# A change to a kernel

A Trainium2 kernel in Tile. Each change is traced through the code before it is run; then its result is given, and at the end why.

## The inputs

From the reference program:

~~~python
D_MODEL = 1024
BATCH = 1
SEQ = 256
DEPTH = 1
N_MEM = 256
NORM_EPS = 1e-6
NEG_INF = -1e30
MIX_WIDTH = D_MODEL
MOBA_WIDTH = MIX_WIDTH // 2
RET_WIDTH = MIX_WIDTH - MOBA_WIDTH
MOBA_HEAD_DIM = 64
MOBA_HEADS = MOBA_WIDTH // MOBA_HEAD_DIM
MOBA_BLOCK = 256
MOBA_TOPK = 3
MOBA_Q_BLOCK = 32
ROPE_THETA = 500000.0
ROPE_DIM = MOBA_HEAD_DIM // 4
RET_HEADS = 4
RET_V_DIM = RET_WIDTH // RET_HEADS
RET_QK_DIM = RET_V_DIM // 2
RET_CHUNK = 128
RET_THETA = 10000.0
CROSS_HEADS = 4
CROSS_HEAD_DIM = D_MODEL // CROSS_HEADS
D_FF = -(-8 * D_MODEL // (3 * 256)) * 256
W_MQ = MOBA_WIDTH
W_MK = MOBA_WIDTH
W_MV = MOBA_WIDTH
W_RQ = RET_HEADS * RET_QK_DIM
W_RK = RET_HEADS * RET_QK_DIM
W_RV = RET_WIDTH
W_RG = RET_WIDTH
IN_PROJ_WIDTH = W_MQ + W_MK + W_MV + W_RQ + W_RK + W_RV + W_RG
kernel_name = "hymba_moba_retnet_sandwich_layer"
_drawn_inputs = setup_inputs
def setup_inputs(seed: int = 0) -> dict:
    key = jax.random.key(seed)
    ks = jax.random.split(key, 16)
    def w(k, shape, fan_in):
        return jax.random.normal(k, shape, jnp.float32) * (fan_in ** -0.5)
    def gain(k):
        return 1.0 + 0.05 * jax.random.normal(k, (DEPTH, D_MODEL), jnp.float32)
    return {
        "x": jax.random.normal(ks[0], (BATCH, SEQ, D_MODEL), jnp.float32),
        "mem": jax.random.normal(ks[1], (BATCH, N_MEM, D_MODEL), jnp.float32),
        "g_pre_mix": gain(ks[2]),
        "w_in": w(ks[3], (DEPTH, D_MODEL, IN_PROJ_WIDTH), D_MODEL),
        "w_out": w(ks[4], (DEPTH, MIX_WIDTH, D_MODEL), MIX_WIDTH),
        "g_post_mix": gain(ks[5]),
        "g_pre_cross": gain(ks[6]),
        "g_mem": gain(ks[7]),
        "w_cq": w(ks[8], (DEPTH, D_MODEL, D_MODEL), D_MODEL),
        "w_ckv": w(ks[9], (DEPTH, D_MODEL, 2 * D_MODEL), D_MODEL),
        "w_co": w(ks[10], (DEPTH, D_MODEL, D_MODEL), D_MODEL),
        "g_post_cross": gain(ks[11]),
        "g_pre_ffn": gain(ks[12]),
        "w_gate_up": w(ks[13], (DEPTH, D_MODEL, 2 * D_FF), D_MODEL),
        "w_down": w(ks[14], (DEPTH, D_FF, D_MODEL), D_FF),
        "g_post_ffn": gain(ks[15]),
    }
def setup_inputs(seed=0):
    import zlib
    import numpy as np
    out = dict(_drawn_inputs(seed))
    spreads = {}
    factors = {}
    for name, (base, spread) in spreads.items():
        noise = np.random.default_rng([zlib.crc32(name.encode()), seed]).standard_normal(out[name].shape)
        drawn = base * np.exp(spread * noise) if base else spread * noise
        out[name] = __import__('jax').numpy.asarray(drawn.astype(out[name].dtype))
    for name, factor in factors.items():
        out[name] = (out[name] * factor).astype(out[name].dtype)
    return out
~~~

## The kernel

This version passes the check below. Parts that the changes do not touch are left out, as marked.

~~~python
from contextlib import ExitStack
import concourse.bass as bass
import concourse.tile as tile
from concourse import mybir
from concourse._compat import with_exitstack
F32 = mybir.dt.float32
F32R = mybir.dt.float32r
BF16 = mybir.dt.bfloat16
AF = mybir.ActivationFunctionType
ALU = mybir.AluOpType
AX = mybir.AxisListType
P = 128
D = 1024
EPS = 1e-6
# ... lines 15 to 22 stand in the diff
ON_CHIP = (3, 4, 2, 1)
# ... lines 24 to 30 stand in the diff
ROW_TILES = tuple(int(what[1:]) for what in USE if what[0] == "r")
ROWS_AT = FFN_Q
SEVEN_AT = ROWS_AT + 2 * len(ROW_TILES)
DOWN_AT = SEVEN_AT + 8 * len(SEVEN)
WAIT = {
    "cpb0": 2, "cpb1": 1, "cpv0": 7, "cpv1": 1, "cu0": 3, "cu1": 4, "ex_c0": 2, "ex_c1": 1, "ex_m00": 0,
    "ex_m10": 0, "ex_m11": 5, "f0_0": 8, "f0_1": 5, "g_add": 1, "g_silu": 5, "gate0": 3, "gate1": 6,
    "gp1": 5, "gp2": 0, "k_add": 0, "k_hl": 3, "lag": 2, "ret": 9, "low": 6, "mq": 0, "mb": 0, "mrow": 4, "ms": 21, "mst": 5,
# ... lines 39 to 42 left out
    "xs": 11, "fg0": 4, "fg1": 0, "xw_cross0": 4, "xw_cross1": 3, "xw_mix0": 4, "xw_mix1": 0,
# ... lines 44 to 48 left out
def tile_hybrid_layer(
    ctx: ExitStack,
# ... lines 51 to 55 left out
    gpost: bass.AP,
    consts: bass.AP,
    weights: bass.AP,
    out: bass.AP,
):
# ... lines 61 to 68 stand in the diff
    pt4 = ctx.enter_context(tc.tile_pool(name="pt4", bufs=3))
    actp = ctx.enter_context(tc.tile_pool(name="actp", bufs=1))
    sm = ctx.enter_context(tc.tile_pool(name="sm", bufs=12))
    psS = ctx.enter_context(tc.tile_pool(name="psS", bufs=1, space=bass.MemoryType.PSUM))
    psB = ctx.enter_context(tc.tile_pool(name="psB", bufs=1, space=bass.MemoryType.PSUM))
    psC = ctx.enter_context(tc.tile_pool(name="psC", bufs=1, space=bass.MemoryType.PSUM))
    def tok(t):
        return slice(t * P, (t + 1) * P)
    def tmp2k(name):
        return t2k.tile([P, 512], F32, tag="t2k", name=name)
# ... lines 79 to 81 left out
    def accS(name, slot=None):
# ... lines 83 to 86 left out
    def accB(name, slot=None):
# ... lines 88 to 100 left out
    x_sb = cpool.tile([P, 2, D], F32, tag="x", name="x_sb")
    junk = cpool.tile([P, D], BF16, tag="junk", name="junk")
# ... lines 103 to 108 left out
    T = {}
    rstd = {}
    emitted = set()
    def need(*keys):
        missing = [k for k in keys if k not in emitted]
        assert not missing, missing
# ... lines 115 to 175 stand in the diff
            if plus is not None:
                nc.vector.tensor_tensor(out=raw, in0=raw, in1=sums[(g, plus)][:, part, :], op=ALU.add)
            if more is not None:
# ... lines 179 to 186 stand in the diff
            nc.vector.tensor_scalar(v[:, :n], ss0, EPS, None, op0=ALU.add)
        else:
            nc.vector.tensor_scalar(v[:, :n], ss0, ss1, EPS, op0=ALU.add, op1=ALU.add)
        r = cpool.tile([P, 8], F32, tag=f"r_{key}", name=f"r_{key}")
        nc.gpsimd.tensor_tensor(out=r[:, :n], in0=v[:, :n], in1=mhalf[:, :n], op=ALU.pow)
        rstd[key] = r
        return r
    def mean_square(dst, src, n):
        nc.scalar.activation(junk[:, :n], src, AF.Square, scale=1.0 / 32.0, accum_out=dst)
    def gain_split(name, g, src, k):
        dst, cols = T[name], slice(0, 256)
        emitted.update(((name, k, 0), (name, k, 1)))
        nc.scalar.activation(dst[:, 0, k, cols], src, AF.Copy, scale=gp[:, g, k:k + 1])
        nc.vector.scalar_tensor_tensor(dst[:, 1, k, cols], src, gp[:, g, k:k + 1], dst[:, 0, k, cols].bitcast(F32),
                                       op0=ALU.mult, op1=ALU.subtract)
    def split4(name, k0, t, c, n=4):
        dst = T[name][:, 0] if name == "fT" else T[name]
        nc.scalar.activation(dst[:, 0, k0:k0 + n, tok(t)], c[:, :n, :], AF.Copy)
        nc.vector.tensor_tensor(out=dst[:, 1, k0:k0 + n, tok(t)], in0=c[:, :n, :],
                                in1=dst[:, 0, k0:k0 + n, tok(t)].bitcast(F32), op=ALU.subtract)
        emitted.update((name, k, t) for k in range(k0, k0 + n))
    def evac(dst, acc, r):
        nc.scalar.activation(dst, acc, AF.Copy, scale=r)
    def row_rms(key):
# ... lines 211 to 214 left out
        nc.scalar.activation(T[f"R_{key}"], c[:, 0:2, :].rearrange("p t k -> p (t k)"), AF.Copy)
    active = []
    step_no = [0]
    resumed = [0]
    def spawn(gen, wait=0):
        active.append([step_no[0] + wait, gen])
    def run_side():
        for item in list(active):
            while item[0] <= step_no[0]:
                resumed[0] += 1
                try:
                    item[0] = step_no[0] + next(item[1])
                except StopIteration:
                    active.remove(item)
                    break
    def moba_qk(kind, t, acc):
        nat = tmp2k(f"nat_{kind}{t}")
        evac(nat, acc, rstd[f"x{t}"][:, 0:1])
        v = nat.rearrange("p (h d) -> p h d", h=8)
        tmp = tmp2k(f"rt_{kind}{t}")
# ... lines 235 to 242 left out
        nc.vector.tensor_tensor(out=v[:, :, 0:16], in0=rc, in1=rt, op=ALU.add)
        yield WAIT[f"rope_{kind}{t}"]
        c = accC(f"c_{kind}{t}")
        for j in range(4):
            nc.tensor.transpose(c[:, j, :], nat[:, j * P:(j + 1) * P], ident)
        nc.scalar.activation(T[f"{kind}T"][:, :, tok(t)], c, AF.Copy)
        emitted.add(f"{kind}{t}")
    def softmax_unit(key, n, keys, scale, fill, row=None, finish=None, after=None):
        hn = n // 2
        s = T.get(f"s_{key}") or [accS(f"s_{key}{b}") for b in range(2)]
# ... lines 253 to 255 left out
        sums = small(f"sum_{key}")
        rs = small(f"rs_{key}")
        p = p4.tile([P, D], F32, tag="p4", name=f"p_{key}")
# ... lines 259 to 292 left out
    def masked_banks(t, g):
# ... lines 294 to 297 left out
        one, two = [s.rearrange("p (h k) -> p h k", k=keys) for s in T[f"s_m{t}{g}"]]
# ... lines 299 to 301 left out
    def moba_unit(t, g, after=None):
# ... lines 303 to 343 left out
    def ret_qk(t, acc):
# ... lines 345 to 360 left out
        nc.scalar.activation(T["rkT"][:, :, tok(t)], c[:, 2:4, :], AF.Copy)
        emitted.add(f"rqk{t}")
    def ret_scores():
        need("rqk0", "rqk1")
        for kb in range(2):
# ... lines 366 to 368 left out
            for j in range(2):
                for e in range(2):
                    rows = slice(64 * e, 64 * e + 64)
                    nc.tensor.matmul(s[e][:, j * n:(j + 1) * n], T["rkT"][rows, j, tok(kb)],
                                     T["rqT"][rows, j, kb * P:256], start=True, stop=True)
            for e in range(2):
                if kb == 0 or e == 0:
                    buf = tmp2k(f"ra{kb}{e}")
# ... lines 377 to 382 left out
    def ret_out(t):
        need("rv0", f"rv{t}")
        o = accS(f"ro{t}")
        v = T["rv"]
        for h in range(4):
            dst = o[:, h * P:(h + 1) * P]
            nc.tensor.matmul(dst, T[f"ra0{h % 2}"][:, h // 2, tok(t)], v[:, 0, h * P:(h + 1) * P], start=True, stop=(t == 0),
                             skip_group_check=True)
            if t == 1:
                nc.tensor.matmul(dst, T[f"ra1{h % 2}"][:, h // 2, :], v[:, 1, h * P:(h + 1) * P], start=False, stop=True,
# ... lines 393 to 398 left out
        on = tmp2k(f"on{t}")
# ... lines 400 to 404 left out
    def ret_gate(t, acc):
        sg = tmp2k(f"rsg{t}")
        nc.scalar.activation(sg, acc, AF.Silu, scale=rstd[f"x{t}"][:, 0:1])
        on = T[f"ron{t}"]
# ... lines 409 to 415 left out
    sums_x = {}
    def load_gpost(i, wait=0):
        if wait:
            yield wait
        g = cpool.tile([P, D], F32, tag="gpost", name=f"gpost{i}")
        nc.sync.dma_start(g, gpost[i:i + 1, :].to_broadcast([P, D]))
        T["gpost"] = g
        yield 0
    def post_half(stage, t, half, acc):
        key = f"{stage}{t}"
        if key not in posts:
# ... lines 427 to 429 left out
        cg[half] = tmp2k(f"cg_{key}{half}")
        nc.vector.tensor_tensor(out=cg[half], in0=acc, in1=T["gpost"][:, half * 512:(half + 1) * 512], op=ALU.mult)
    def post_add(stage, t):
        ss, cg = posts.pop(f"{stage}{t}")
        r = inv_rms(f"p_{stage}{t}", ss[:, 0:1], ss[:, 1:2])
        for half in range(2):
            xs = x_sb[:, t, half * 512:(half + 1) * 512]
            nc.vector.scalar_tensor_tensor(xs, cg[half], r[:, 0:1], xs, op0=ALU.mult, op1=ALU.add)
    def post_and_pre(stage, t, g, dst_name, key):
        post_add(stage, t)
        yield WAIT[f"xa_{stage}{t}"]
        ss = small(f"ssx_{stage}{t}")
# ... lines 442 to 453 stand in the diff
                k = half * 4 + j
                nc.tensor.transpose(a[:, j * P:(j + 1) * P], src[:, k * P:(k + 1) * P], ident)
            for j in range(4):
                k = half * 4 + j
                nc.scalar.activation(dst[:, 0, k, tok(t)], a[:, j * P:(j + 1) * P], AF.Copy, scale=gp[:, g, k:k + 1])
            for j in range(4):
                k = half * 4 + j
# ... lines 461 to 467 stand in the diff
        if stage == "cross" and t == 1 and SEVEN:
            spawn(token_sums(), WAIT["ts"])
    def keep_tokens(t, half, g, a):
        for j in range(4):
            k = half * 4 + j
            if k % 2 == 0 and t == 0:
                sums_x[k // 2] = tmp2k(f"xs{k // 2}")
            nc.scalar.activation(sums_x[k // 2][:, (k % 2) * 256 + t * P:(k % 2) * 256 + t * P + P],
                                 a[:, j * P:(j + 1) * P], AF.Copy, scale=gp[:, g, k:k + 1])
        emitted.add(("xs", half, t))
        yield 0
    def tri(dst, a, b, start, stop):
        nc.tensor.matmul(dst, a[0], b[0], start=start, stop=False, skip_group_check=True)
        nc.tensor.matmul(dst, a[0], b[1], start=False, stop=False, skip_group_check=True)
        nc.tensor.matmul(dst, a[1], b[0], start=False, stop=stop, skip_group_check=True)
    def hi_lo(hi, lo, src):
        nc.scalar.activation(hi, src, AF.Copy)
        nc.vector.tensor_tensor(out=lo, in0=src, in1=hi.bitcast(F32), op=ALU.subtract)
    def half_tiles(name):
        return [pt4.tile([P, 4, 256], F32R, tag="pt4", name=f"{name}{i}") for i in range(2)]
    def cross_unit(t):
        def fill(s):
            qh, ql, kh, kl = T["cqh"], T["cql"], T["ckh"], T["ckl"]
            for h in range(4):
                for kk in range(2):
                    k = 2 * h + kk
                    tri(s[h // 2][:, (h % 2) * 256:(h % 2 + 1) * 256],
                        (qh[:, k, tok(t)], ql[k // 4][:, k % 4, tok(t)]), (kh[:, k, :], kl[:, k, :]), kk == 0, kk == 1)
                if h == 1:
                    yield WAIT[f"sc_c{t}"]
            emitted.add(f"cs{t}")
        def finish(b, src):
            if "pth" not in T:
                need("cs0", "cs1")
                T["pth"] = actp.tile([P, 8, 256], F32R, tag="ret", name="pth")
                T["ptl"] = half_tiles("ptl")
            hi_lo(T["pth"][:, 4 * b:4 * b + 4, tok(t)], T["ptl"][b][:, :, tok(t)], src)
            emitted.add(f"pc{t}{b}")
        return softmax_unit(f"c{t}", 4, 256, 0.0625, fill, rstd[f"x1{t}"], finish)
    def cross_pv(hp):
        need(f"pc0{hp}", f"pc1{hp}")
        for pair in range(2):
            a = accS(f"co{hp}{pair}").rearrange("p (j q) -> p j q", j=2)
            k0 = 4 * hp + 2 * pair
            h = k0 // 2
            for i in range(2):
                n = slice((k0 + i) * P, (k0 + i + 1) * P)
                for mb in range(2):
                    tri(a[:, i, :], (T["cvh"][:, mb, n], T["cvl"][:, mb, n]),
                        (T["pth"][:, 2 * h + mb, :], T["ptl"][hp][:, 2 * pair + mb, :]), mb == 0, mb == 1)
            hi_lo(T["oT"][:, 0, k0:k0 + 2, :], T["oT"][:, 1, k0:k0 + 2, :], a)
            emitted.update(("oT", k0 + i, t) for i in range(2) for t in range(2))
            if pair == 0:
                yield WAIT[f"cpb{hp}"]
    def ffn_gate_T(i, acc):
        buf = tmp2k(f"sg{i}")
        T[f"sg{i}"] = buf
        sg = buf[:, 0:256]
        nc.scalar.activation(sg, acc[:, 256:512], AF.Copy)
        yield WAIT["g_add"]
        nc.vector.tensor_tensor(out=sg, in0=acc[:, 0:256], in1=sg, op=ALU.add)
        yield WAIT["g_silu"]
        nc.scalar.activation(sg, sg, AF.Silu)
        emitted.add(f"sg{i}")
    def ffn_up_T(i, acc):
        buf = T.pop(f"sg{i}")
        f = buf[:, 256:512]
        nc.scalar.activation(f, acc[:, 256:512], AF.Copy)
        yield WAIT["u_add"]
        nc.vector.tensor_tensor(out=f, in0=acc[:, 0:256], in1=f, op=ALU.add)
        yield WAIT["u_mul"]
        need(f"sg{i}")
# ... lines 540 to 543 left out
        dst = T["f5"] if i >= 20 else T["fT"][:, (i // 4) % 2]
        hi_lo(dst[:, 0, i % 4, :], dst[:, 1, i % 4, :], f)
        emitted.update(("fT", i, t) for t in range(2))
        if i < 20:
            emitted.difference_update(("fT", i - 8, t) for t in range(2))
    def token_sums():
# ... lines 550 to 558 stand in the diff
                                    op=ALU.subtract)
            nc.vector.tensor_tensor(out=c[:, 256:384], in0=c[:, 128:256], in1=x[:, 0:P], op=ALU.subtract)
            nc.vector.tensor_tensor(out=c[:, 384:512], in0=c[:, 256:384], in1=x[:, 256:384], op=ALU.add)
            yield WAIT["ts0"]
            hi_lo(T["comb"][i][:, 0].rearrange("p c m -> p (c m)"), T["comb"][i][:, 1].rearrange("p c m -> p (c m)"), c)
            emitted.add(f"comb{i}")
            yield WAIT["ts1"]
    def token_operand(m, i):
        plain_k = {1: (2 * i, 0), 2: (2 * i + 1, 0), 4: (2 * i + 1, 1)}
        if m in plain_k:
            k, t = plain_k[m]
            return T["x2T"][:, 0, k, tok(t)], T["x2T"][:, 1, k, tok(t)]
        need(f"comb{i}")
        c = {7: 0, 5: 1, 6: 2, 3: 3}[m]
        return T["comb"][i][:, 0, c, :], T["comb"][i][:, 1, c, :]
    def f_store(g, t, f):
# ... lines 575 to 577 left out
        dst = T["fT"][:, g % 2]
        nc.scalar.activation(dst[:, 0, :, tok(t)], c, AF.Copy)
        nc.vector.tensor_tensor(out=dst[:, 1, :, tok(t)], in0=c, in1=dst[:, 0, :, tok(t)].bitcast(F32), op=ALU.subtract)
        emitted.update(("fT", 4 * g + i, t) for i in range(4))
        emitted.difference_update(("fT", 4 * g - 8 + i, t) for i in range(4))
    parts = {}
    def seven_done(g, m, acc):
        if m == 1:
            accs[(g, "Z")] = home_bank(g, "Z")
            nc.scalar.activation(accs[(g, "Z")], acc, AF.Copy)
        elif m in (5, 6):
            parts[(g, m)] = tmp2k(f"s{m}_{g}")
            nc.scalar.activation(parts[(g, m)], acc, AF.Copy)
        elif m == 2:
            parts[(g, 1)] = tmp2k(f"s1_{g}")
            nc.scalar.activation(parts[(g, 1)], acc, AF.Silu)
            emitted.add(("silu", g))
        elif m == 3:
            need(("silu", g))
            f = parts[(g, 6)]
            nc.vector.tensor_tensor(out=f, in0=acc, in1=f, op=ALU.subtract)
            nc.vector.tensor_tensor(out=f, in0=f, in1=parts[(g, 1)], op=ALU.mult)
            yield WAIT["s_t0"]
            f_store(g, 0, f)
        elif m == 7:
            nc.vector.tensor_tensor(out=parts[(g, 5)], in0=parts[(g, 5)], in1=acc, op=ALU.subtract)
        else:
            sg = tmp2k(f"sg1_{g}")
            nc.scalar.activation(sg, acc, AF.Silu)
            yield WAIT["s_mul"]
            nc.vector.tensor_tensor(out=sg, in0=parts[(g, 5)], in1=sg, op=ALU.mult)
# ... lines 609 to 611 left out
    def final(t, n):
        nc.sync.dma_start(out[tok(t), n], x_sb[:, t, n])
    def in_done(chunk, t, acc):
# ... lines 615 to 623 left out
        elif chunk == 3:
            evac(T["rv"][:, t, :], acc, rstd[f"x{t}"][:, 0:1])
            emitted.add(f"rv{t}")
# ... lines 627 to 631 left out
        else:
            evac(T["mv"][:, t, :], acc, rstd[f"x{t}"][:, 0:1])
            emitted.add(f"mv{t}")
# ... lines 635 to 674 left out
    def co_done(c, t, acc):
        post_half("cross", t, c, acc)
        if c == 1:
            spawn(post_and_pre("cross", t, 3, "x2T", "x2"))
            if t == 1:
                spawn(load_gpost(2, WAIT["gp2"]))
    def down_done(half, acc):
# ... lines 682 to 684 left out
        ss, cg = posts.pop("ffn0")
        mean_square(ss[:, 1:2], acc, 512)
        r = inv_rms("p_ffn0", ss[:, 0:1], ss[:, 1:2])
        cg[1] = tmp2k("cg_ffn01")
        nc.vector.tensor_tensor(out=cg[1], in0=acc, in1=T["gpost"][:, 512:1024], op=ALU.mult)
        for h in range(2):
            xs = x_sb[:, 0, h * 512:(h + 1) * 512]
            nc.vector.scalar_tensor_tensor(xs, cg[h], r[:, 0:1], xs, op0=ALU.mult, op1=ALU.add)
        for a, b in zip(FIRST_OUT, FIRST_OUT[1:]):
            final(0, slice(a, b))
    ends = []
    def last_done(a, b, src):
        if not ends:
            T["cg"] = p4.tile([P, D], F32, tag="p4", name="cg_ffn1")
            T["ss"] = small("ss_ffn1")
        ends.append(a)
# ... lines 701 to 705 left out
        if n == 2:
            T["ss_sum"] = small("ss_sum")
            nc.vector.tensor_tensor(out=T["ss_sum"][:, 0:1], in0=ss[:, 0:1], in1=ss[:, 1:2], op=ALU.add)
        if n == 3:
            for a, b in zip(LAST_OUT, LAST_OUT[1:]):
                xs = x_sb[:, 1, a:b]
                nc.vector.scalar_tensor_tensor(xs, cg[:, a:b], r[:, 0:1], xs, op0=ALU.mult, op1=ALU.add)
                final(1, slice(a, b))
    steps = []
    nq = [0]
    def col_steps(order, tiles, done, st, skip=0):
        count, seen = {}, {}
        for c, _ in order:
            count[c] = count.get(c, 0) + 1
        base = nq[0]
        nq[0] += len(order)
        seqs = [(i, t) for ts in tiles for i in range(len(order)) for t in ts]
        for i, t in seqs:
            c, kp = order[i]
            s = seen.get((c, t), 0)
# ... lines 726 to 728 left out
            steps.append(("col", base + i, t, st, kp, (c, t), s == 0, s + 1 == count[c], done))
    def row_steps(tiles, done, st):
        for i in tiles:
            for half in range(2):
                steps.append(("row", nq[0], half, st, i, done))
            nq[0] += 1
# ... lines 735 to 742 left out
    early = [(c, kp) for kp in range(4) for c in (0, 1)]
    for q in range(EARLY):
        for c in range(2):
            steps.append(("first", q, c))
            if q == 0 and c == 0:
                steps.append(("none", 0))
    col_steps(early, both, in_done, "xT", EARLY)
    for c in range(2, 6):
        col_steps(plain([c]), both, in_done, "xT")
    mark("out")
    for c in range(2):
        col_steps([(c, kp) for kp in (2, 3, 0, 1)], both, out_done, "mixT")
    mark("k")
    row_steps(range(8), k_done, "memT")
    mark("cq")
    row_steps(range(8), cq_done, "x1T")
# ... lines 759 to 764 stand in the diff
        return ffn_up_T(i - 100, acc) if i >= 100 else ffn_gate_T(i, acc)
    def add(q_item):
        items.append(q_item)
        return len(items) - 1
    def seven_items(g, w0):
        b = {"11": w0, "12": w0 + 2, "21": w0 + 4, "22": w0 + 6}
        one, two, three = HOMES[g][:3]
        held = HOMES[g][3] if three else None
        here = g in ON_CHIP
        plus = {1: three if held == "12" else None, 5: two if here else None, 6: three if held == "21" else None,
                3: three if held == "12" else None}
        more = {1: "12", 5: "22", 6: "21", 3: "12"}
        chain = {m: (kind, w, home, plus.get(m), None if plus.get(m) else more.get(m))
                 for m, kind, w, home in ((1, "first", "11", one), (3, "first", "22", two), (5, "sum", None, one),
                                          (6, "sum", None, one), (7, "sum", None, two), (4, "sum", None, one))}
        if held == "21":
            chain[2] = ("first", "21", three, None, None)
        if held == "12":
            for part in range(2):
                beside[(g, one, part)] = (three, b["12"] + part)
        made = {(2, part): ("w", b["21"] + part) for part in range(2)}
        for m, (kind, source, home, plus, more) in chain.items():
            for part in range(2):
                made[(m, part)] = (kind, b[source] + part if source else None, g, home, part, plus,
                                   None if more is None else b[more] + part, m)
        return made
    def seven_step(g, m, part, q):
        acc = {1: "X", 6: "X", 7: "X", 4: "X", 2: "Z", 5: "Y", 3: "Y"}[m]
        begin = part == 0 and m in (1, 5)
        steps.append(("seven", q, g, m, part, acc, begin))
    place = {}
    made = {g: seven_items(g, SEVEN_AT + 8 * n) for n, g in enumerate(SEVEN)}
    for what in SPLIT + [f"d{k}" for k in DOWN_END]:
        if what[0] == "r":
            w = ROWS_AT + 2 * ROW_TILES.index(int(what[1:]))
            place[what] = [add(("w", w + up)) for up in range(2)]
        elif what[0] == "d":
            place[what] = add(("w", DOWN_AT + int(what[1:])))
        else:
            place[what] = [add(made[int(what[0])][(int(what[2]), part)]) for part in range(2)]
    for what in USE:
        if what[0] == "r":
            for up in range(2):
                for half in range(2):
                    steps.append(("row", place[what][up], half, "x2T", int(what[1:]) + 100 * up, gu_done))
        elif what[0] == "d":
            k = int(what[1:])
            for t in range(2):
                steps.append(("down", place[what], t, k // 4, k % 4, (0, 1)))
        else:
            for part in range(2):
                seven_step(int(what[0]), int(what[2]), part, place[what][part])
    blocks = [(place[f"d{k}"], k) for k in DOWN_END]
    for q, k in blocks:
        steps.append(("down", q, 0, k // 4, k % 4, (0, 1)))
    for half, piece in ((1, (0, 256)), (0, (0, 512)), (1, (256, 512))):
        for q, k in blocks:
            steps.append(("down", q, 1, k // 4, k % 4, (half,), piece))
    NQ = len(items)
    for tag in ("qv", "kT", "ret"):
        used = [q for q, item in enumerate(items) if item[0] != "w" and tag in (item[3], item[5])]
        kept[tag] = used[0], used[-1]
    loads, last_read = {}, {}
    for q, item in enumerate(items):
        if item[0] == "w":
            continue
        kind, w, g, home, part, plus = item[:6]
        if kind == "first":
            firsts[q] = [(g, home, part, w)]
            if (g, home, part) in beside:
                firsts[q].append((g, beside[(g, home, part)][0], part, beside[(g, home, part)][1]))
            for key in firsts[q]:
                loads.setdefault(key[:2], []).append(key)
        for h in (home, plus):
            if h:
                last_read[(g, h)] = q
    if HOME_LOADS != "early":
        for home in ("kT", "qv", "ret"):
            users = [key for key in loads if key[1] == home]
            for a, b in zip(users, users[1:]):
                follows[b] = a
                released.setdefault(last_read[a], []).extend(sorted(loads[b], key=lambda k: k[2]))
    last_use, first_use = {}, {}
    for i, s in enumerate(steps):
        last_use[s[1]] = i
        first_use.setdefault(s[1], i)
    due = {NQ: len(steps)}
    for q in reversed(range(NQ)):
        due[q] = min(first_use[q], due[q + 1] - 1)
    after = {}
    for q, item in enumerate(items):
# ... lines 856 to 863 stand in the diff
    warm = accC("warm").rearrange("p j k -> p (j k)")
    def one(n):
        return nc.const_aps.tensor(1.0, [P, n], BF16)
    for _ in range(WARM):
        nc.tensor.matmul(warm, one(P), one(512), start=True, stop=True)
    qv = actp.tile([P, 2048], F32, tag="qv", name="qv")
    T["qT"] = qv[:, 0:1024].rearrange("p (j m) -> p j m", j=4)
    T["mv"] = qv[:, 1024:2048].rearrange("p (t d) -> p t d", t=2)
    kr = actp.tile([P, 2048], F32, tag="kT", name="kr")
    T["kT"] = kr[:, 0:1024].rearrange("p (j m) -> p j m", j=4)
    T["rqT"] = kr[:, 1024:1536].rearrange("p (j m) -> p j m", j=2)
    T["rkT"] = kr[:, 1536:2048].rearrange("p (j m) -> p j m", j=2)
    rvd = actp.tile([P, 2048], F32, tag="ret", name="rvd")
    T["rv"] = rvd[:, 0:1024].rearrange("p (t d) -> p t d", t=2)
# ... lines 878 to 895 stand in the diff
    def mem_stats():
        mn = []
        for t in range(2):
            m = pt4.tile([P, D], F32, tag="pt4", name=f"memn{t}")
            nc.sync.dma_start(m, mem[tok(t), :])
            mn.append(m)
# ... lines 902 to 904 left out
        for t in range(2):
            ss = small(f"ss_mem{t}")
            mean_square(ss[:, 0:1], mn[t], D)
# ... lines 908 to 910 left out
    def x_load():
        for t in range(2):
            nc.sync.dma_start(x_sb[:, t, :], x[tok(t), :])
        nc.sync.dma_start(cst[:, :C_DEC], consts[:, :C_DEC])
        yield 0
    def x_stats():
        for t in range(2):
            ss = small(f"ss_x{t}")
            mean_square(ss[:, 0:1], x_sb[:, t, :], D)
            inv_rms(f"x{t}", ss[:, 0:1])
        yield 0
    def mem_split():
        mr = [p4.tile([P, 4, 256], F32, tag="p4", name=f"mr{i}") for i in range(2)]
        for i in range(2):
            nc.sync.dma_start(mr[i], memT[:, 4 * i:4 * i + 4, :])
        yield 4
        st_tile("memT", "stA")
# ... lines 928 to 951 stand in the diff
        if i == starts["out"] - 2:
            spawn(mem_split(), 0)
        if i == starts["k"]:
            st_tile("x1T", "stB")
            T["ckh"] = actp.tile([P, 8, 256], F32R, tag="kT", name="ckh")
            T["ckl"] = actp.tile([P, 8, 256], F32R, tag="qv", name="ckl")
        if i == starts["cq"]:
            T["cqh"] = actp.tile([P, 8, 256], F32R, tag="ret", name="cqh")
# ... lines 960 to 966 stand in the diff
            T["fT"] = f
# ... lines 968 to 994 stand in the diff
        elif s[0] == "row":
            _, q, half, st, nt, done = s
            if half == 0:
                accs["row"] = accB(f"acc{i}", 1 + q % 2 if q >= FFN_Q else None)
            acc = accs["row"]
            if half == 0:
                need(*[(st, k, t) for k in range(8) for t in range(2)])
# ... lines 1002 to 1004 left out
            ops = [(k, 1) for k in wide] + [(k, 0) for k in narrow]
            if q % 2 and half == 0:
                ops = ops[2:] + ops[:2]
            for k, w in ops:
# ... lines 1009 to 1018 stand in the diff
        elif s[0] == "down":
            _, q, t, j, kk, halves = s[:6]
            c0, c1 = s[6] if len(s) > 6 else (0, 512)
            for half in halves:
                dk = (t, half)
                first = dk not in downs
                if first:
                    downs[dk] = accS(f"down{t}{half}")
                acc = downs[dk]
                last = 4 * j + kk == DOWN_END[-1]
# ... lines 1029 to 1036 stand in the diff
                nc.tensor.matmul(bank, fl, wh, start=False, stop=last, skip_group_check=True)
                if last and t:
                    last_done(half * 512 + c0, half * 512 + c1, bank)
                elif last:
                    down_done(half, acc)
        elif s[0] == "seven":
            _, q, g, m, part, name, begin = s
# ... lines 1044 to 1055 stand in the diff
        if i in opening:
            opening[i]()
        if i in late:
            spawn(late[i]())
        run_side()
        quiet = resumed[0] == 0
        resumed[0] = 0
# ... lines 1063 to 1069 stand in the diff
                near = due[q] - i <= (WAIT["near"] if i - split_at[q - 1] >= 2 else WAIT["now"])
            else:
# ... lines 1072 to 1077 stand in the diff
def _layout(inputs):
    import numpy as np
    a = {k: np.asarray(v) for k, v in inputs.items()}
    def cols(w, c0, order, n=512):
        return [w[kp * 256:(kp + 1) * 256, c0:c0 + n].reshape(2, P, n).transpose(1, 0, 2).reshape(P, 2 * n)
# ... lines 1083 to 1086 left out
    blocks += [w_in[k * P:(k + 1) * P, 0:D] for k in k4]
# ... lines 1088 to 1094 left out
    def rows(w, i):
        return [w[:, i * P:(i + 1) * P].reshape(8, P, P).transpose(1, 0, 2).reshape(P, D)]
# ... lines 1097 to 1102 left out
    for half in range(2):
# ... lines 1104 to 1109 left out
    def quarter(k_half, c0):
        ks = [2 * i + k_half for i in range(4)]
        return [np.concatenate([gu[k * P:(k + 1) * P, c0:c0 + 512] for k in ks[2 * b:2 * b + 2]], axis=1) for b in range(2)]
    def seven(j):
        return [b for k_half in range(2) for c0 in (512 * j, ff + 512 * j) for b in quarter(k_half, c0)]
# ... lines 1115 to 1118 left out
    weights = np.stack(blocks)
# ... lines 1120 to 1126 left out
    c[:, C_ID:C_ID + P] = np.eye(P, dtype=f4)
    i = np.arange(P)
    c[:, C_MASK + P:C_MASK + 2 * P] = np.where(i[None, :] <= i[:, None], 0.0, -1e30)
    pos = np.arange(256, dtype=f4)
    m_inv = np.power(f4(500000.0), -np.arange(8, dtype=f4) * f4(2.0) / f4(16)).astype(f4)
    r_inv = (f4(1.0) / np.power(f4(10000.0), np.linspace(0.0, 1.0, 32, dtype=f4))).astype(f4)
    for inv, oc, os_ in ((m_inv, C_MCOS, C_MSIN), (r_inv, C_RCOS, C_RSIN)):
        ang = pos[:, None] * inv[None, :]
        co, si = np.cos(ang), np.sin(ang)
        d = 2 * inv.shape[0]
        for t in range(2):
            rows = slice(t * P, (t + 1) * P)
            c[:, oc + t * d:oc + (t + 1) * d] = np.concatenate([co[rows], co[rows]], axis=1)
            c[:, os_ + t * d:os_ + (t + 1) * d] = np.concatenate([-si[rows], si[rows]], axis=1)
    diff = np.arange(256, dtype=np.float64)[None, :] - i[:, None]
# ... lines 1142 to 1145 left out
    return {
# ... lines 1147 to 1152 left out
        "weights": weights,
    }
def kernel(**inputs):
# ... lines 1156 to 1161 left out
    for name, v in _layout(inputs).items():
        arrays[f"in_{name}_dram"] = v
        args.append(nc.dram_tensor(f"in_{name}_dram", v.shape, _mybir.dt.from_np(v.dtype), kind="ExternalInput").ap())
    args.append(nc.dram_tensor("out_0_dram", (256, D), _mybir.dt.float32, kind="ExternalOutput").ap())
# ... lines 1166 to 1169 left out
~~~

## The check

Each version is built for the chip and then run in the instruction-level simulator with its race detector on. The run must end, and the outputs must be finite and agree with the reference within bounds. A version can fail by a data race, a semaphore race, a deadlock, NaN or inf, wrong values, a read of memory that it has not written, or a refusal by the build. The simulator fills memory that was never written with NaN and refuses most reads of bytes that still belong to an earlier tile. Tile gives a tile its slot at its first write; tiles of one tag take their slots in the order in which the code first writes them, while other ready work may be reordered; a deadlock over slots is found when the kernel is built. The race detector takes semaphore waits and drains, with what follows from them, as order. Queue order serves between TensorE's matmuls and transposes, except in the row-tile case below; on another engine it does not order a compute instruction's write after an earlier compute instruction's read, whatever the distance. It also counts as data races, when nothing orders them, two engines on one PSUM bank and 32-partition quadrant, reads included; two matmuls from different row tiles of one tiling mode into one bank and quadrant; and two Pool instructions in which different Q7 cores both read or both write the same 16 partitions, the cores being counted from each operand's start partition. A wait on an engine's compute instruction covers its earlier compute instructions. Most reads of SBUF or PSUM bytes last written under another tensor's name are refused, padding included.

## Change 1, to the kernel above

~~~diff
--- before.py
+++ after.py
@@ -15,8 +15,11 @@
 MOBA_HEADS = 8
 RET_HEADS = 4
 CROSS_HEADS = 4
-RING = 9
+PAGES = 24
 RAW = 6
+CO_HELD = (2, 3)
+PT_HELD = 1
+KEEP_X = 1
 FFN_Q = 64
 HOMES = {0: ('kT', 'qv', None, ''), 1: ('ret', 'qv', None, ''), 2: ('qv', 'kT', 'ret', '21'), 3: ('qv', 'kT', 'ret', '21'), 4: ('kT', 'qv', 'ret', '12')}
 SEVEN = tuple(HOMES)
@@ -24,7 +27,7 @@
 HOME_LOADS = "late-pool"
 USE = '0:1 1:1 0:2 1:2 r20 r21 0:5 0:6 0:3 0:7 0:4 d20 1:5 d0 1:6 d1 1:3 d2 d3 1:7 d21 1:4 2:1 d4 2:2 2:5 2:6 2:3 2:7 d5 2:4 3:1 d7 3:2 d9 d6 d8 3:5 3:6 3:3 3:7 d10 3:4 d11 d12 d13 d14 4:1 4:5 4:2 4:6 4:3 4:7 d15 4:4'.split()
 SPLIT = '0:1 1:1 0:2 1:2 r20 0:5 r21 0:6 0:3 0:7 0:4 d20 1:5 d0 1:6 d1 1:3 d2 d3 1:7 d21 1:4 2:1 2:2 d4 2:5 2:6 2:3 2:7 d5 2:4 3:2 3:1 d7 d6 d9 d8 3:5 3:3 3:6 3:7 3:4 d10 d12 d11 d14 d13 4:1 4:2 4:5 4:6 4:3 d15 4:7 4:4'.split()
-LEAD = 4
+LEAD = 12
 DOWN_END = (16, 17, 18, 19)
 FIRST_OUT = (0, 512, 768, 1024)
 LAST_OUT = (0, 768, 1024)
@@ -61,8 +64,7 @@
     nc = tc.nc
     ctx.enter_context(tc.manual_schedule())
     cpool = ctx.enter_context(tc.tile_pool(name="cpool", bufs=1))
-    hlp = ctx.enter_context(tc.tile_pool(name="hlp", bufs=RING))
-    rawp = ctx.enter_context(tc.tile_pool(name="rawp", bufs=RAW))
+    pagep = ctx.enter_context(tc.tile_pool(name="pagep", bufs=1))
     stp = ctx.enter_context(tc.tile_pool(name="stp", bufs=1))
     t2k = ctx.enter_context(tc.tile_pool(name="t2k", bufs=7))
     p4 = ctx.enter_context(tc.tile_pool(name="p4", bufs=2))
@@ -115,61 +117,83 @@
     def st_tile(name, tag):
         T[f"{name}_k"] = stp.tile([P, 8, 512], F32R, tag=tag, name=name)
         T[name] = T[f"{name}_k"].rearrange("p k (s m) -> p s k m", s=2)
-    raws, hls = {}, {}
+    hls, raws = {}, {}
     items = [("w", q) for q in range(FFN_Q)]
-    queue = []
+    queue, early, loaded = [], [], set()
     sums = {}
     def load_home(engine, g, home, part, w):
         if part == 0:
             sums[(g, home)] = actp.tile([P, 2, D], F32, tag=home, name=f"sum_{home}{g}")
         engine.dma_start(sums[(g, home)][:, part, :], weights[w])
-    def load_weight():
-        if not queue:
-            return
-        free = ("oT", 7, 1) in emitted
-        q = queue.pop(next(n for n, q in enumerate(queue) if free or items[q][0] == "w"))
-        kind, w = items[q][:2]
-        if kind == "w":
-            raws[q] = rawp.tile([P, D], F32, tag="raw", name=f"raw{q}")
-            nc.sync.dma_start(raws[q], weights[w])
-        else:
-            for key in firsts[q]:
-                if key[:2] not in follows:
-                    load_home(nc.sync, *key)
-            load_weight()
-    homes = {}
-    ringed = []
+        loaded.add((g, home, part))
+    slots, kept, loans, page_free = {}, {}, {}, {}
     split_at = {}
-    kept = {}
     beside = {}
     firsts, follows, released = {}, {}, {}
-    def free_home(q, i):
-        if len(ringed) < RING or last_use[ringed[-RING]] + WAIT["lag"] <= i:
-            return "hl"
+    def pages(i):
+        tags = [f"g{n}" for n in range(PAGES)]
+        tags = [tag for tag in tags if page_free.get(tag, -1) <= i]
+        return sorted(tags, key=lambda tag: page_free.get(tag, -1))
+    def take_page(name, dtype, tag, until):
+        page_free[tag] = until
+        return pagep.tile([P, D], dtype, tag=tag, name=name)
+    def free_slots(q, i):
+        tags = []
+        if CO_AT <= q < CO_AT + 8 and i >= starts["co"] - 1:
+            tags += [f"st{n}" for n, k in enumerate(CO_HELD) if q == CO_AT + k]
         if q >= FFN_Q and ("oT", 7, 1) in emitted:
-            for tag, (a, b) in kept.items():
-                if not a - WAIT["ret"] < q <= b and (tag not in homes or last_use[homes[tag]] + WAIT["lag"] <= i):
-                    return tag
-        return None
-    def split_weight(q, parts=1, home="hl"):
+            tags += [tag for tag, (a, b) in kept.items() if not a - WAIT["ret"] < q <= b]
+        tags = [tag for tag in tags if tag not in slots or last_use[slots[tag]] + WAIT["lag"] <= i]
+        if tags:
+            return tags[:1]
+        two = pages(i - WAIT["lag"])[:2]
+        return two if len(two) == 2 else []
+    def take_slot(q, tags):
+        if len(tags) == 2:
+            hls[q] = [take_page(f"hl{q}{e}", F32R, tag, last_use[q]) for e, tag in enumerate(tags)]
+            return
+        tag = tags[0]
+        slots[tag] = q
+        if tag[:2] == "st":
+            if not loans:
+                loans["st"] = stp.tile([P, 2, 2, D], F32R, tag="stA", name="co_hl")
+            hls[q] = [loans["st"][:, int(tag[2]), e, :] for e in range(2)]
+        else:
+            h = actp.tile([P, 2, D], F32R, tag=tag, name=f"hl{q}")
+            hls[q] = [h[:, e, :] for e in range(2)]
+    def take_raw(q, i):
+        tag = pages(i)[0]
+        raws[q] = (take_page(f"raw{q}", F32, tag, 10 ** 6), tag)
+        return raws[q][0]
+    def load_weight(i=-1, most=99):
+        if ("oT", 7, 1) in emitted:
+            for q in [q for q in early if pending_split and q <= pending_split[0] + LEAD
+                      and all(key[:2] in follows or key[1] not in slots or last_use[slots[key[1]]] <= i for key in firsts[q])]:
+                early.remove(q)
+                for key in firsts[q]:
+                    if key[:2] not in follows:
+                        load_home(nc.sync, *key)
+        while queue and most:
+            if len(raws) >= RAW or not pages(i):
+                return
+            q = queue.pop(0)
+            most -= 1
+            nc.sync.dma_start(take_raw(q, i), weights[items[q][1]])
+    def split_weight(q, parts=1, tags=None):
         kind = items[q][0]
         if kind == "w":
-            raw = raws.pop(q)
+            raw, page = raws.pop(q)
+            page_free[page] = step_no[0]
         else:
-            g, tag, part = items[q][2:5]
-            raw = sums[(g, tag)][:, part, :]
-        if home == "hl":
-            ringed.append(q)
-            h = hlp.tile([P, 2, D], F32R, tag="hl", name=f"hl{q}")
-        else:
-            homes[home] = q
-            h = actp.tile([P, 2, D], F32R, tag=home, name=f"hl{q}")
+            g, home, part = items[q][2:5]
+            raw = sums[(g, home)][:, part, :]
+        take_slot(q, tags or free_slots(q, step_no[0]))
+        hi, lo = hls[q]
         w = D // parts
         for i in range(parts):
             n = slice(i * w, (i + 1) * w)
-            nc.scalar.activation(h[:, 0, n], raw[:, n], AF.Copy)
-            nc.vector.tensor_tensor(out=h[:, 1, n], in0=raw[:, n], in1=h[:, 0, n].bitcast(F32), op=ALU.subtract)
-        hls[q] = h
+            nc.scalar.activation(hi[:, n], raw[:, n], AF.Copy)
+            nc.vector.tensor_tensor(out=lo[:, n], in0=raw[:, n], in1=hi[:, n].bitcast(F32), op=ALU.subtract)
         split_at[q] = step_no[0]
         if kind != "w":
             plus, more = items[q][5:7]
@@ -179,8 +203,6 @@
                 nc.gpsimd.dma_start(raw, weights[more], accum_op=ALU.add)
             for key in released.get(q, ()):
                 load_home(nc.gpsimd if HOME_LOADS == "late-pool" else nc.sync, *key)
-        if kind == "w":
-            load_weight()
     def inv_rms(key, ss0, ss1=None, n=1):
         v = small(f"v_{key}")
         if ss1 is None:
@@ -442,12 +464,12 @@
         mean_square(ss[:, 0:1], x_sb[:, t, :], D)
         inv_rms(f"{key}{t}", ss[:, 0:1])
         yield WAIT[f"xw_{stage}{t}"]
-        dst = T[dst_name]
         src = x_sb[:, t, :]
         if stage == "cross":
             src = p4.tile([P, D], F32, tag="p4", name=f"xn{t}")
             nc.scalar.activation(src, x_sb[:, t, :], AF.Copy, scale=rstd[f"{key}{t}"][:, 0:1])
             yield WAIT[f"xn{t}"]
+        dst = T[dst_name]
         for half in range(2):
             a = accS(f"xt_{stage}{t}{half}")
             for j in range(4):
@@ -461,7 +483,7 @@
                 nc.vector.scalar_tensor_tensor(dst[:, 1, k, tok(t)], a[:, j * P:(j + 1) * P], gp[:, g, k:k + 1],
                                                dst[:, 0, k, tok(t)].bitcast(F32), op0=ALU.mult, op1=ALU.subtract)
                 emitted.add((dst_name, k, t))
-            if stage == "cross":
+            if stage == "cross" and KEEP_X:
                 spawn(keep_tokens(t, half, g, a), WAIT[f"xk{t}"])
             if half == 0:
                 yield WAIT[f"xh_{stage}{t}"]
@@ -550,9 +572,17 @@
         T["comb"] = [(pt4 if i < 3 else p4).tile([P, 2, 4, P], F32R, tag="pt4" if i < 3 else "p4", name=f"comb{i}")
                      for i in range(4)]
         for i in range(4):
-            need(("xs", i // 2, 0), ("xs", i // 2, 1))
-            x = sums_x[i]
-            pair = x.rearrange("p (e m) -> p e m", e=2)
+            if KEEP_X:
+                need(("xs", i // 2, 0), ("xs", i // 2, 1))
+                x = sums_x[i]
+                pair = x.rearrange("p (e m) -> p e m", e=2)
+            else:
+                need(*[("x2T", 2 * i + e, t) for e in range(2) for t in range(2)])
+                x = tmp2k(f"xs{i}")
+                pair = x.rearrange("p (e m) -> p e m", e=2)
+                ks = slice(2 * i, 2 * i + 2)
+                nc.vector.tensor_tensor(out=pair, in0=T["x2T"][:, 0, ks, :].bitcast(F32),
+                                        in1=T["x2T"][:, 1, ks, :].bitcast(F32), op=ALU.add)
             c = tmp2k(f"cs{i}")
             nc.vector.tensor_tensor(out=c[:, 0:256].rearrange("p (e m) -> p e m", e=2),
                                     in0=x[:, 0:256].rearrange("p (e m) -> p e m", e=2), in1=pair[:, :, P:256],
@@ -759,6 +789,7 @@
     mark("v")
     col_steps(plain([0, 1]), both, v_done, "memT")
     mark("co")
+    CO_AT = nq[0]
     col_steps([(0, 0), (0, 1), (1, 0), (1, 1), (0, 2), (0, 3), (1, 2), (1, 3)], first_then, co_done, "oT")
     mark("ffn")
     def gu_done(i, acc):
@@ -856,8 +887,10 @@
         if item[0] == "sum":
             after[q] = max(p for p in range(q) if items[p][0] != "w" and items[p][2:5] == item[2:5])
     nc.gpsimd.memset(mhalf, -0.5)
-    raws[0] = rawp.tile([P, D], F32, tag="raw", name="raw0")
-    nc.scalar.dma_start(raws[0][:, 0:512], weights[0, :, 0:512])
+    pending_split = list(range(2, NQ))
+    for q in range(2):
+        take_raw(q, -1)
+    nc.scalar.dma_start(raws[0][0][:, 0:512], weights[0, :, 0:512])
     xr = [p4.tile([P, 4, 256], F32, tag="p4", name=f"xr{i}") for i in range(2)]
     nc.scalar.dma_start(xr[0][:, 1, :], gx[:, 288:544])
     nc.scalar.preload_act_table(AF.Exp)
@@ -878,18 +911,16 @@
     T["decay"] = rvd[:, 1024:2048].rearrange("p (h i) -> p h i", h=RET_HEADS)
     st_tile("xT", "stA")
     st_tile("mixT", "stB")
-    raws[1] = rawp.tile([P, D], F32, tag="raw", name="raw1")
     nc.sync.dma_start(xg, gx[:, 0:288])
-    nc.sync.dma_start(raws[0][:, 512:1024], weights[0, :, 512:1024])
-    nc.sync.dma_start(raws[1][:, 0:512], weights[1, :, 0:512])
-    nc.sync.dma_start(raws[1][:, 512:1024], weights[1, :, 512:1024])
+    nc.sync.dma_start(raws[0][0][:, 512:1024], weights[0, :, 512:1024])
+    nc.sync.dma_start(raws[1][0][:, 0:512], weights[1, :, 0:512])
+    nc.sync.dma_start(raws[1][0][:, 512:1024], weights[1, :, 512:1024])
     nc.sync.dma_start(xr[0][:, 2:4, :], gx[:, 544:1056].rearrange("p (k m) -> p k m", k=2))
-    queue[:] = sorted((q for q in range(2, len(items)) if items[q][0] in ("w", "first")),
-                      key=lambda q: q if items[q][0] == "w" else q - LEAD + 0.5)
-    load_weight()
-    load_weight()
+    queue[:] = [q for q in range(2, NQ) if items[q][0] == "w"]
+    early[:] = [q for q in range(NQ) if items[q][0] == "first"]
+    load_weight(-1, 2)
     nc.sync.dma_start(xr[1], gx[:, 1056:2080].rearrange("p (k m) -> p k m", k=4))
-    load_weight()
+    load_weight(-1, 1)
     def x_split(*ks):
         for k in ks:
             gain_split("xT", 0, xr[k // 4][:, k % 4, :], k)
@@ -928,24 +959,24 @@
         for k in range(8):
             gain_split("memT", 2, mr[k // 4][:, k % 4, :], k)
             yield 1
-    raw = raws.pop(0)
-    hls[0] = hlp.tile([P, 2, D], F32R, tag="hl", name="hl0")
-    ringed.append(0)
+    raw, page = raws.pop(0)
+    page_free[page] = -1
+    take_slot(0, free_slots(0, 99)[:2])
+    hi, lo = hls[0]
     for c in range(2):
         n = slice(c * 512, (c + 1) * 512)
         if c == 0:
-            nc.vector.tensor_copy(hls[0][:, 0, n], raw[:, n])
+            nc.vector.tensor_copy(hi[:, n], raw[:, n])
             gain_split("xT", 0, xg[:, 32:288], 0)
         else:
-            nc.scalar.activation(hls[0][:, 0, n], raw[:, n], AF.Copy)
-        nc.vector.tensor_tensor(out=hls[0][:, 1, n], in0=raw[:, n], in1=hls[0][:, 0, n].bitcast(F32), op=ALU.subtract)
-    load_weight()
+            nc.scalar.activation(hi[:, n], raw[:, n], AF.Copy)
+        nc.vector.tensor_tensor(out=lo[:, n], in0=raw[:, n], in1=hi[:, n].bitcast(F32), op=ALU.subtract)
+    load_weight(-1, 1)
     x_split(1)
-    split_weight(1, 2)
+    split_weight(1, 2, free_slots(1, 99))
     x_split(2, 3)
     opening = {4: lambda: x_split(4, 5), 7: lambda: x_split(6, 7)}
     late = {WAIT["xd"]: x_load, WAIT["xs"]: x_stats, WAIT["ms"]: mem_stats}
-    pending_split = list(range(2, NQ))
     accs, downs = {}, {}
     for i, s in enumerate(steps):
         step_no[0] = i
@@ -960,7 +991,7 @@
             T["cql"] = half_tiles("cql")
         if i == starts["v"]:
             st_tile("oT", "stB")
-        if i == starts["co"]:
+        if i == starts["co"] + CO_HELD[-1] + 9:
             st_tile("x2T", "stA")
         if i == starts["ffn"]:
             f = stp.tile([P, 2, 2, 4, 256], F32R, tag="stB", name="fT")
@@ -968,27 +999,27 @@
         if s[0] == "first":
             _, q, c = s
             need(("xT", q, 0))
-            h = hls[q][:, :, c * 512:(c + 1) * 512]
+            h = [w[:, c * 512:(c + 1) * 512] for w in hls[q]]
             for a, (hx, hw) in enumerate(((0, 0), (1, 0), (0, 1))):
                 for t in range(2):
                     begin = q == 0 and a == 0
                     if begin:
                         accs[(c, t)] = accS(f"acc{c}{t}")
-                    nc.tensor.matmul(accs[(c, t)], T["xT"][:, hx, q, tok(t)], h[:, hw, :], start=begin, stop=False)
+                    nc.tensor.matmul(accs[(c, t)], T["xT"][:, hx, q, tok(t)], h[hw], start=begin, stop=False)
         elif s[0] == "col":
             _, q, t, st, kp, key, first, last, done = s
             if first:
                 accs[key] = accC(f"acc{i}").rearrange("p j k -> p (j k)") if st == "memT" and key == (1, 0) else accB(f"acc{i}")
             acc = accs[key]
-            h = hls[q].rearrange("p s (k n) -> p s k n", k=2)
+            h = [w.rearrange("p (k n) -> p k n", k=2) for w in hls[q]]
             for kk in range(2):
                 k = 2 * kp + kk
                 need((st, k, t))
                 xh = T[st][:, 0, k, tok(t)]
                 xl = T[st][:, 1, k, tok(t)]
-                nc.tensor.matmul(acc, xh, h[:, 0, kk, :], start=(first and kk == 0), stop=False)
-                nc.tensor.matmul(acc, xh, h[:, 1, kk, :], start=False, stop=False)
-                nc.tensor.matmul(acc, xl, h[:, 0, kk, :], start=False, stop=(last and kk == 1))
+                nc.tensor.matmul(acc, xh, h[0][:, kk, :], start=(first and kk == 0), stop=False)
+                nc.tensor.matmul(acc, xh, h[1][:, kk, :], start=False, stop=False)
+                nc.tensor.matmul(acc, xl, h[0][:, kk, :], start=False, stop=(last and kk == 1))
             if last:
                 del accs[key]
                 done(key[0], t, acc)
@@ -1009,10 +1040,10 @@
                 begin = half == 0 and (k, w) == ops[0]
                 end = half == 1 and (k, w) == ops[-1]
                 if w:
-                    nc.tensor.matmul(acc, hls[q][:, 0, k * P:(k + 1) * P], T[f"{st}_k"][:, k, :], start=begin, stop=end,
+                    nc.tensor.matmul(acc, hls[q][0][:, k * P:(k + 1) * P], T[f"{st}_k"][:, k, :], start=begin, stop=end,
                                      skip_group_check=True)
                 else:
-                    nc.tensor.matmul(acc[:, 0:256], hls[q][:, 1, k * P:(k + 1) * P], T[st][:, 0, k, :], start=begin,
+                    nc.tensor.matmul(acc[:, 0:256], hls[q][1][:, k * P:(k + 1) * P], T[st][:, 0, k, :], start=begin,
                                      stop=end, skip_group_check=True)
             if half == 1:
                 spawn(done(nt, acc))
@@ -1029,8 +1060,8 @@
                 need(("fT", 4 * j + kk, t))
                 f = T["f5"] if j == 5 else T["fT"][:, j % 2]
                 fh, fl = f[:, 0, kk, tok(t)], f[:, 1, kk, tok(t)]
-                wh = hls[q][:, 0, half * 512 + c0:half * 512 + c1]
-                wl = hls[q][:, 1, half * 512 + c0:half * 512 + c1]
+                wh = hls[q][0][:, half * 512 + c0:half * 512 + c1]
+                wl = hls[q][1][:, half * 512 + c0:half * 512 + c1]
                 bank = acc[:, c0:c1]
                 nc.tensor.matmul(bank, fh, wh, start=first, stop=False, skip_group_check=True)
                 nc.tensor.matmul(bank, fh, wl, start=False, stop=False, skip_group_check=True)
@@ -1044,12 +1075,12 @@
             if begin:
                 accs[(g, name)] = home_bank(g, name)
             acc = accs[(g, name)]
-            h = hls[q].rearrange("p s (k n) -> p s k n", k=2)
+            h = [w.rearrange("p (k n) -> p k n", k=2) for w in hls[q]]
             for kk in range(2):
                 xh, xl = token_operand(m, 2 * part + kk)
                 end = part == 1 and kk == 1
                 for n, (a, w) in enumerate(((xh, 0), (xh, 1), (xl, 0))):
-                    nc.tensor.matmul(acc, a, h[:, w, kk, :], start=begin and kk == 0 and n == 0, stop=end and n == 2,
+                    nc.tensor.matmul(acc, a, h[w][:, kk, :], start=begin and kk == 0 and n == 0, stop=end and n == 2,
                                      skip_group_check=True)
             if part == 1:
                 spawn(seven_done(g, m, accs[(g, name)]))
@@ -1063,7 +1094,7 @@
         if pending_split:
             q = pending_split[0]
             paced = q <= 2 + WAIT["pace"] * 0.01 * i
-            home = free_home(q, i)
+            home = (q in raws if items[q][0] == "w" else items[q][2:5] in loaded) and free_slots(q, i)
             hold = 0 <= i - starts["ffn"] + WAIT["hold0"] < WAIT["hold"] and q - s[1] > WAIT["hold_low"]
             if q >= FFN_Q:
                 paced = q not in after or split_at[after[q]] + WAIT["sum"] <= i
@@ -1072,6 +1103,7 @@
                 near = q - s[1] <= WAIT["low"]
             if paced and home and not hold and (quiet or near):
                 split_weight(pending_split.pop(0), 2 if q < 4 else 1, home)
+        load_weight(i)
     step_no[0] += 1000
     run_side()
     assert not active and not pending_split
~~~

### Trace

1. The hunks in order.
 - Constants: `PAGES = 24` replaces `RING = 9`; `CO_HELD`, `PT_HELD`, `KEEP_X` are new; `LEAD` goes from 4 to 12.
 - Pools: `hlp` and `rawp` become `pagep`, bufs=1, tags g0 to g23, each [P, 1024] fp32.
 - Bookkeeping: `pages`, `take_page`, `free_slots`, `take_slot`, `take_raw`, and a new `load_weight`. `split_weight` writes separate `hi` and `lo` tiles and no longer calls `load_weight`.
 - `post_and_pre`: `dst = T[dst_name]` moves below the yields. `keep_tokens` is gated by `KEEP_X`, and `token_sums` gets a second branch.
 - `CO_AT = nq[0]`; opening loads go through `take_raw`; weight 0 gets its slot by `take_slot(0, free_slots(0, 99)[:2])`.
 - `x2T` is made at `starts["co"] + 12`, and `co_hl` borrows tag stA before it.
 - Matmul operands index `hls[q][0]` and `hls[q][1]`; `load_weight(i)` ends each trip.

2. Space. Before: 9 x 2 x 4096 = 73,728 bytes plus 6 x 4096 = 24,576, making 98,304 per partition. After: 24 x 4096 = 98,304. `co_hl` is 2 x 2 x 1024 x 4 = 16,384 bytes, and stA holds 8 x 512 x 4 = 16,384. Growth is zero.

3. Name check. `early` is bound to [] near the top and later rebound by `early = [(c, kp) for kp in range(4) for c in (0, 1)]`. `col_steps` builds its list eagerly, before `early[:] = [q for q in range(NQ) if items[q][0] == "first"]` overwrites it in place. `load_weight` first runs after that, so the clash does nothing in the printed lines.

4. First pages, by hand. `page_free` is empty. `take_raw(0, -1)`: `pages(-1)` lists all 24 tags, since each has default -1 <= -1, so raw0 takes g0 and `page_free["g0"] = 10 ** 6`. `take_raw(1, -1)` gives raw1 g1. `load_weight(-1, 2)` gives raw2 g2 and raw3 g3. `load_weight(-1, 1)` gives raw4 g4. The `early` branch is skipped because ("oT", 7, 1) is not in `emitted`.

5. Weight 0. The lines are `raw, page = raws.pop(0)`, then `page_free[page] = -1`, then `take_slot(0, free_slots(0, 99)[:2])`. Can the list contain g0? For q = 0 the `CO_AT` and `FFN_Q` branches give nothing, so `tags` is empty and `two = pages(i - WAIT["lag"])[:2]` runs with 99 - 2 = 97. Pages g1 to g4 stand at 10 ** 6 and drop out. g0 stands at -1 and passes, as do g5 to g23. The sort key is -1 for all of them and the sort is stable, so the order begins g0, g5. Hence `hi` is "hl00" on g0 and `lo` is "hl01" on g5.

6. What then happens to g0? raw0 is the tile on g0, and with bufs=1 the tag has one slot. raw0's reads all come after the new tile is taken: `nc.vector.tensor_copy(hi[:, n], raw[:, n])` for c = 0, `nc.scalar.activation(hi[:, n], raw[:, n], AF.Copy)` for c = 1, and a subtraction with `in0=raw[:, n]` in both. The first write of hl00 is that `tensor_copy`. It needs the slot, and the slot comes free when every accessor of raw0 is done. One accessor of raw0 is the same `tensor_copy`; another is `nc.vector.tensor_tensor(out=lo[:, n], in0=raw[:, n], in1=hi[:, n].bitcast(F32), ...)`, which needs hl00 written. The write waits for itself and for its consumers. No trip count or wait value avoids it.

7. Is it the same for weight 1? `split_weight(1, 2, free_slots(1, 99))` evaluates the argument before `raws.pop(q)`, while g1 still stands at 10 ** 6. Its pages differ from raw1's. In the main loop `home = (...) and free_slots(q, i)` is likewise taken before the pop, so a raw page never appears in its own split. Only weight 0 frees its page first.

8. Later reuse. After a split `page_free[page] = step_no[0]`, and `load_weight(i)` may put a DMA on that page in the same step. That tile is created after every read of the old raw in program order, so the slot waits point backwards only. The hi and lo pages carry `last_use[q]`, and that step's matmuls are issued before `load_weight(i)` of the trip. No cycle arises here.

9. Is stA's order sound? co starts at q = 56 (8 + 16 + 8 + 8 + 8 + 8). `free_slots` grants st0 and st1 only for q = 58 and 59 and only from `starts["co"] - 1`, at the end of the trip that issues memT's last matmul. If `first_then` runs all of t = 0 before t = 1, q 59 is last read at co + 8 + 3 = co + 11, one trip before `st_tile("x2T", "stA")`. The definition of `first_then` is left out, so this is conditional.

10. Does the moved `dst` find `T["x2T"]`? Under that order the t = 0 chain starts at co + 7 and passes `xa_cross0`, 4 and `xn0` before the lookup, so the two unseen waits must sum to at least 1. They are left out, and no fault is claimed.

11. Matmul operands. `hls[q][0]` is [P, 1024] F32R, viewed as `(k n)` with k=2, so `h[0][:, kk, :]` is [P, 512], as before. The actp branch returns two [P, D] views of one tile, of the same shape. With `KEEP_X = 1` the new branch of `token_sums` never runs.

12. Ranking. The g0 cycle is certain on every schedule and sits in the opening lines, ahead of everything in steps 9 and 10. A deadlock over slots is found at build, so the forecast is that the build reports raw0 and hl00 waiting on each other. The weaker alternative is a refused read of raw0 after hl00 owns its bytes, should the slot be handed over early.

Verdict before the run: it deadlocks (chance of passing: 4 in 100).

### Result

The version deadlocked.

~~~text
DeadlockException: Deadlock detected!
Tile hl00_130 (needed by I-132, InstTensorCopy from kernel.py::969) is waiting for a slot of tag 'g0' of pool 'pagep' (bufs=1); all of that tag's slots are held by raw0_96.
Tile raw12_245 (needed by I-246, InstDMACopy from kernel.py::181) is waiting for a slot of tag 'g2' of pool 'pagep' (bufs=1); all of that tag's slots are held by raw2_123.
If the tiles on a line above must be live at the same time, raise bufs= for their tag or give some of them another tag.
  line 1198, in kernel: with _tile.TileContext(nc) as tc:
~~~

## Trying a fix

Steps 5 and 6 found this: hl00_130, first written by I-132, waits for g0 held by raw0_96. The wait of raw12_245 for g2 likely only follows. Weight 0 must choose its pages before `page_free[page] = -1`; step 7 clears the other splits.

~~~diff
--- before.py
+++ after.py
@@ -961,6 +961,6 @@
             yield 1
     raw, page = raws.pop(0)
+    take_slot(0, free_slots(0, 99)[:2])
     page_free[page] = -1
-    take_slot(0, free_slots(0, 99)[:2])
     hi, lo = hls[0]
     for c in range(2):
~~~

g0 still stands at 10 ** 6 when the pages are chosen, so hl00 and hl01 take g5 and g6. raw5 then reuses g0 behind raw0's reads, and weight 1 takes g7 and g8. Space stays 98,304 bytes. The risk is a fault hidden later: a home loaded early by `LEAD = 12` while `free_slots` may still lend tag qv to weights up to 71, or the left-out waits around x2T. Chance of passing: 72 in 100.

The patched version deadlocked.

~~~text
DeadlockException: Deadlock detected!
Tile hl70_2288 (needed by I-2289, InstActivation from kernel.py::195) is waiting for a slot of tag 'qv' of pool 'actp' (bufs=1); all of that tag's slots are held by sum_qv0_2264.
Tile raw96_2414 (needed by I-2415, InstDMACopy from kernel.py::181) is waiting for a slot of tag 'g5' of pool 'pagep' (bufs=1); all of that tag's slots are held by raw72_1991.
If the tiles on a line above must be live at the same time, raise bufs= for their tag or give some of them another tag.
  line 1198, in kernel: with _tile.TileContext(nc) as tc:
~~~

### A second try, on top of the first

The first fault is gone; another that it hid now shows. hl70_2288 wants tag qv while sum_qv0_2264 holds it. By `SPLIT`, `0:3` is items 80 and 81, whose home is qv, so `kept["qv"]` starts at 80. With `WAIT["ret"]` at 9, `free_slots` lends qv up to weight 71. `load_weight`, however, loads item 80's home once `q <= pending_split[0] + LEAD`, that is from weight 68 on, since `LEAD` became 12. So the home was loaded first and weight 70 then took its tag. The sum stays live until the splits of 80 and 81 and beyond, which come after that of 70. The line on raw96_2414 and raw72_1991 likely follows. Repair: lend no home tag through its kept range once a home is loaded there; this leaves `LEAD` alone.

~~~diff
--- before.py
+++ after.py
@@ -143,5 +143,6 @@
             tags += [f"st{n}" for n, k in enumerate(CO_HELD) if q == CO_AT + k]
         if q >= FFN_Q and ("oT", 7, 1) in emitted:
-            tags += [tag for tag, (a, b) in kept.items() if not a - WAIT["ret"] < q <= b]
+            tags += [tag for tag, (a, b) in kept.items()
+                     if q > b or (q <= a - WAIT["ret"] and all(key[1] != tag for key in loaded))]
         tags = [tag for tag in tags if tag not in slots or last_use[slots[tag]] + WAIT["lag"] <= i]
         if tags:
~~~

Weight 70 now finds qv in `loaded` and takes two pages instead. A weight that borrowed qv before the load is covered already: the load waits until `last_use` of that weight is reached. kT and ret start at 64 and 66, so neither was lent this early. Space is unchanged. Weights 68 to 71 may now wait for pages; at most six raws leave 18 pages, or nine pairs, which should suffice. Left-out waits remain the main risk. Chance of passing: 80 in 100.

The patched version passed the check.

The run confirms that both slot cycles are gone from the build; the patched version was not run on a chip. The patch cures both faults. It gives up lending qv to weights up to 71 once that home is loaded. The fallback `tags or free_slots(q, step_no[0])` in `split_weight` would not repeat the first slip: the page freed just before it stands at `step_no[0]`, and with `WAIT["lag"]` at 2 `free_slots` takes only pages that stand at `step_no[0] - 2` or less.

## Why change 1 failed

Two rules decide the case, both from the code and the messages. A source's page may be offered again only after the destination's pages are chosen, because with bufs=1 the new tile's first write waits for every accessor of the old one. Before the change, the separate pools `hlp` and `rawp` made that clash impossible.

A home tag may not be lent once a sum has been loaded on it, when the borrower is split before the items that use the sum. An earlier split would then wait for a later one, while the splits keep their order in the code.

Before the change, the queue placed item 80's home after weight 76. Counting five raws in flight, the home was loaded at the split of 70, so only weight 71 could still meet it. The new test opens that window at 68.

On a chip. The build stops while the instructions are being ordered, so no program exists and nothing reaches a chip.

The trace in hindsight. The forecast of a build deadlock was right for the first fault; steps 5 and 6 decided it. The trace did not see the second. Step 8 checked the pages and found no cycle there, but no step set the new early load of homes against the loan of their tags in `free_slots`, although step 1 lists `LEAD` at 12.

Step 8 also did not foresee the raw12 and raw2 line, which is likely only the stuck copy's shadow.

Steps 9 and 10 rested on left-out lines, `first_then` and two waits. The patched version keeps those lines and passes, which settles that `T["x2T"]` is found in time.

To carry over. When a hand-written page allocator replaces separate pools, check at every split that the source's page cannot be among the pages chosen for its destination, most of all in opening code that is written out apart from the shared function. Where a tag is both lent and loaded ahead, check also that no loan can follow the load before the loaded tile is used.
